# Reordering of the sliding-window query and gate projections, the gate steps and the step-merge lead in the per-layer schedule

A Trainium2 kernel in raw Bass, reviewed for correctness before it was run.

## The reference

~~~python
import jax, jax.numpy as jnp
from jax import lax
import numpy as np
D_MODEL = 1024
BATCH = 1
SEQ = 1024
DEPTH = 2
CHUNK = 64
N_META = 16
HEAD_DIM = 64
SB_HEADS = D_MODEL // 2 // HEAD_DIM
SWA_Q_HEADS = D_MODEL // 2 // HEAD_DIM
SWA_KV_HEADS = SWA_Q_HEADS // 4
SWA_GROUP = SWA_Q_HEADS // SWA_KV_HEADS
SWA_WINDOW = 128
WINDOW_CHUNKS = SWA_WINDOW // CHUNK
SB_BLOCK = 128
ROPE_THETA = 10000.0
NORM_EPS = 1e-6
SB_WIDTH = SB_HEADS * HEAD_DIM
SWA_Q_WIDTH = SWA_Q_HEADS * HEAD_DIM
SWA_KV_WIDTH = SWA_KV_HEADS * HEAD_DIM
D_MIX = SB_WIDTH + SWA_Q_WIDTH
D_IN = 4 * SB_WIDTH + 2 * SWA_Q_WIDTH + 2 * SWA_KV_WIDTH
kernel_name = "hybrid_stickbreak_swa_sink_meta"
def rmsnorm(x, g):
    xf = x.astype(jnp.float32)
    y = xf * lax.rsqrt(jnp.mean(xf * xf, axis=-1, keepdims=True) + NORM_EPS)
    return (y * g.astype(jnp.float32)).astype(x.dtype)
def rope(x, pos):
    half = HEAD_DIM // 2
    inv = jnp.power(ROPE_THETA, -jnp.arange(half, dtype=jnp.float32) / half)
    ang = pos.astype(jnp.float32)[:, None] * inv[None, :]
    cos = jnp.cos(ang)[None, :, None, :]
    sin = jnp.sin(ang)[None, :, None, :]
    xf = x.astype(jnp.float32)
    x1, x2 = xf[..., :half], xf[..., half:]
    return jnp.concatenate([x1 * cos - x2 * sin, x2 * cos + x1 * sin], axis=-1).astype(x.dtype)
def stick_breaking_attention(q, k, v):
    B, L = q.shape[0], q.shape[1]
    S = L - N_META
    scale = HEAD_DIM ** -0.5
    qf = q.astype(jnp.float32) * scale
    kf = k.astype(jnp.float32)
    vf = v.astype(jnp.float32)
    def block(q_start, nq):
        nk = q_start + nq
        z = jnp.einsum('bqhd,bkhd->bhqk', qf[:, q_start:nk], kf[:, :nk])
        t = q_start + jnp.arange(nq)
        s = jnp.arange(nk)
        causal = s[None, :] < t[:, None]
        log_beta = jax.nn.log_sigmoid(z)
        log_1m = jnp.where(causal, log_beta - z, 0.0)
        tail = lax.cumsum(log_1m, axis=3, reverse=True) - log_1m
        a = jnp.where(causal, jnp.exp(log_beta + tail), 0.0)
        return jnp.einsum('bhqk,bkhd->bqhd', a, vf[:, :nk])
    outs = [block(0, N_META)]
    outs += [block(N_META + i * SB_BLOCK, SB_BLOCK) for i in range(S // SB_BLOCK)]
    return jnp.concatenate(outs, axis=1).reshape(B, L, SB_WIDTH)
def _softmax_with_sink(logits, sink):
    sink_col = jnp.broadcast_to(sink, logits.shape[:-1] + (1,))
    return jax.nn.softmax(jnp.concatenate([logits, sink_col], axis=-1), axis=-1)[..., :-1]
def _band(xc):
    n = xc.shape[1]
    pad_tail = [(0, 0)] * (xc.ndim - 2)
    parts = [jnp.pad(xc, [(0, 0), (w, 0)] + pad_tail)[:, :n] for w in range(WINDOW_CHUNKS - 1, -1, -1)]
    return jnp.concatenate(parts, axis=2)
def sliding_window_gqa(q, k, v, sinks):
    B, L = q.shape[0], q.shape[1]
    S = L - N_META
    n = S // CHUNK
    scale = HEAD_DIM ** -0.5
    qf = q.astype(jnp.float32).reshape(B, L, SWA_KV_HEADS, SWA_GROUP, HEAD_DIM) * scale
    kf = k.astype(jnp.float32)
    vf = v.astype(jnp.float32)
    sink = sinks.astype(jnp.float32).reshape(SWA_KV_HEADS, SWA_GROUP)
    qm, qr = qf[:, :N_META], qf[:, N_META:]
    km, kr = kf[:, :N_META], kf[:, N_META:]
    vm, vr = vf[:, :N_META], vf[:, N_META:]
    s_mm = jnp.einsum('bqhgd,bkhd->bhgqk', qm, km)
    p_mm = _softmax_with_sink(s_mm, sink[None, :, :, None, None])
    o_m = jnp.einsum('bhgqk,bkhd->bqhgd', p_mm, vm)
    qc = qr.reshape(B, n, CHUNK, SWA_KV_HEADS, SWA_GROUP, HEAD_DIM)
    kb = _band(kr.reshape(B, n, CHUNK, SWA_KV_HEADS, HEAD_DIM))
    vb = _band(vr.reshape(B, n, CHUNK, SWA_KV_HEADS, HEAD_DIM))
    s_band = jnp.einsum('bnqhgd,bnkhd->bhgnqk', qc, kb)
    key_shift = WINDOW_CHUNKS - 1 - jnp.arange(WINDOW_CHUNKS * CHUNK) // CHUNK
    valid = jnp.arange(n)[:, None] >= key_shift[None, :]
    s_band = jnp.where(valid[:, None, :], s_band, -jnp.inf)
    s_meta = jnp.einsum('bnqhgd,bkhd->bhgnqk', qc, km)
    p = _softmax_with_sink(jnp.concatenate([s_meta, s_band], axis=-1),
                           sink[None, :, :, None, None, None])
    o_r = (jnp.einsum('bhgnqk,bkhd->bnqhgd', p[..., :N_META], vm)
           + jnp.einsum('bhgnqk,bnkhd->bnqhgd', p[..., N_META:], vb))
    o_r = o_r.reshape(B, S, SWA_KV_HEADS, SWA_GROUP, HEAD_DIM)
    return jnp.concatenate([o_m, o_r], axis=1).reshape(B, L, SWA_Q_WIDTH)
def hybrid_layer(h, pos, norm_g, w_in, w_out, sinks):
    B, L = h.shape[0], h.shape[1]
    u = rmsnorm(h, norm_g)
    proj = jnp.einsum('bld,de->ble', u, w_in)
    widths = [SB_WIDTH] * 4 + [SWA_Q_WIDTH, SWA_KV_WIDTH, SWA_KV_WIDTH, SWA_Q_WIDTH]
    splits = np.cumsum(widths)[:-1].tolist()
    sb_q, sb_k, sb_v, sb_g, sw_q, sw_k, sw_v, sw_g = jnp.split(proj, splits, axis=-1)
    sb_o = stick_breaking_attention(sb_q.reshape(B, L, SB_HEADS, HEAD_DIM),
                                    sb_k.reshape(B, L, SB_HEADS, HEAD_DIM),
                                    sb_v.reshape(B, L, SB_HEADS, HEAD_DIM))
    sb_o = sb_o * jax.nn.silu(sb_g.astype(jnp.float32))
    qr = rope(sw_q.reshape(B, L, SWA_Q_HEADS, HEAD_DIM), pos)
    kr = rope(sw_k.reshape(B, L, SWA_KV_HEADS, HEAD_DIM), pos)
    sw_o = sliding_window_gqa(qr, kr, sw_v.reshape(B, L, SWA_KV_HEADS, HEAD_DIM), sinks)
    sw_o = sw_o * jax.nn.silu(sw_g.astype(jnp.float32))
    mix = jnp.concatenate([sb_o, sw_o], axis=-1).astype(h.dtype)
    return h + jnp.einsum('ble,ed->bld', mix, w_out)
def setup_inputs(seed: int = 0) -> dict:
    key = jax.random.key(seed)
    ks = jax.random.split(key, 7)
    f32 = jnp.float32
    x = jax.random.normal(ks[0], (BATCH, SEQ, D_MODEL), f32)
    meta_tokens = jax.random.normal(ks[1], (N_META, D_MODEL), f32)
    norm_g = 1.0 + 0.02 * jax.random.normal(ks[2], (DEPTH, D_MODEL), f32)
    w_in = jax.random.normal(ks[3], (DEPTH, D_MODEL, D_IN), f32) * D_MODEL ** -0.5
    w_out = jax.random.normal(ks[4], (DEPTH, D_MIX, D_MODEL), f32) * D_MIX ** -0.5
    sinks = 0.5 * jax.random.normal(ks[5], (DEPTH, SWA_Q_HEADS), f32)
    final_norm_g = 1.0 + 0.02 * jax.random.normal(ks[6], (D_MODEL,), f32)
    return {"x": x, "meta_tokens": meta_tokens, "norm_g": norm_g, "w_in": w_in,
            "w_out": w_out, "sinks": sinks, "final_norm_g": final_norm_g}
def reference(x, meta_tokens, norm_g, w_in, w_out, sinks, final_norm_g):
    B = x.shape[0]
    meta = jnp.broadcast_to(meta_tokens.astype(x.dtype)[None], (B, N_META, D_MODEL))
    h = jnp.concatenate([meta, x], axis=1)
    pos = jnp.arange(h.shape[1], dtype=jnp.int32)
    for l in range(DEPTH):
        h = hybrid_layer(h, pos, norm_g[l], w_in[l], w_out[l], sinks[l])
    return rmsnorm(h, final_norm_g)[:, N_META:]
_drawn_inputs = setup_inputs
def setup_inputs(seed=0):
    import zlib
    import numpy as np
    out = dict(_drawn_inputs(seed))
    spreads = {}
    factors = {'norm_g': 4.528, 'sinks': 64.0, 'final_norm_g': 7.493}
    for name, (base, spread) in spreads.items():
        noise = np.random.default_rng([zlib.crc32(name.encode()), seed]).standard_normal(out[name].shape)
        drawn = base * np.exp(spread * noise) if base else spread * noise
        out[name] = __import__('jax').numpy.asarray(drawn.astype(out[name].dtype))
    for name, factor in factors.items():
        out[name] = (out[name] * factor).astype(out[name].dtype)
    return out
~~~

## The kernel before

This version passed the check below.

Parts that the change does not touch are left out, as marked.

~~~python
from contextlib import ExitStack
import numpy as np
import concourse.bass as bass
from concourse import mybir
F32 = mybir.dt.float32
F32R = mybir.dt.float32r
BF16 = mybir.dt.bfloat16
ACT = mybir.ActivationFunctionType
ALU = mybir.AluOpType
AX = mybir.AxisListType
DEPTH, D, SEQ, META = 2, 1024, 1024, 16
L = META + SEQ
HD = 64
PAIRS = 4
KT = D // 128
BLOCKS = 1 + SEQ // 128
DIN = 3328
SCALE = HD ** -0.5
EPS = 1e-6
MASKED = -1e30
CHUNKS = [(0, 352), (352, 344), (696, 344)]
CMAX = 352
IN_TILES = DIN // 128
TILES = IN_TILES + KT
Z_RING, T_RING, PT_RING, O_RING = 2, 2, 5, 2
P_RING = 4
def q_start(b):
    return 0 if b == 0 else META + 128 * (b - 1)
def n_queries(b):
    return META if b == 0 else 128
def chunk_of(token):
    return max(c for c in range(3) if CHUNKS[c][0] <= token)
def key_segments(b):
    nk = META + 128 * b
    n = -(-nk // 512)
    step = -(-nk // (8 * n)) * 8
    cuts = list(range(0, nk, step)) + [nk]
    return [(cuts[i], cuts[i + 1]) for i in reversed(range(len(cuts) - 1))]
def tile_order():
    order = []
    for p in range(PAIRS):
        v, q, k, g = ("v", p, 1024 + 128 * p), ("q", p, 128 * p), ("k", p, 512 + 128 * p), ("g", p, 1536 + 128 * p)
        order += [v, g, q, k] if p == 0 else [v, q, k, g]
    order += [("sk", 0, 2560), ("sv", 0, 2688), ("sq", 0, 2048)]
    for s in range(PAIRS):
        order += ([("sq", s + 1, 2048 + 64 * (s + 1))] if s + 1 < PAIRS else []) + [("sg", s, 2816 + 64 * s)]
    return order
ORDER = tile_order()
TILE_OF = {(kind, p): j for j, (kind, p, _) in enumerate(ORDER)}
WEIGHT = dict(Z=1.5, T=0.6, T_meta=0.4, AV=0.6, AV_meta=0.4, SZ=1.0, SD=0.3, ST=0.7, SAV=0.5, gate=0.0)
OUT_ORDER = [0, 2, 1, 3, 4, 5, 6, 7]
def layer_steps():
    def proj(kind, p):
        j = TILE_OF[kind, p]
        return [[("proj", j, c)] for c in range(2)] + [[("proj", j, 2)] + ([("split_w", j + 2)] if j + 2 < TILES else [])]
    def sb_unit(p):
        v, q, k, g = (proj(kind, p) for kind in "vqkg")
        v[2].append(("shift_v", p))
        q[0].append(("turn_v", p, 0))
        q[1] += [("turn_v", p, 1), ("turn_v", p, 2)]
        if p == 0:
            start = [("norm", 1, 0), ("high", 1, 0), ("low", 1, 0)] + v[0] + [("norm", 2, 0)] + g[0]
            start += [("high", 2, 0), ("low", 2, 0)]
            return [start, v[1] + g[1], v[2] + g[2]] + q + k
        return v + q + k + g
    def swa_start():
        k, v, q = proj("sk", 0), proj("sv", 0), proj("sq", 0)
        k[1].append(("rope_k", 0))
        k[2].append(("rope_k", 1))
        v[0].insert(0, ("rope_k", 2))
        q[1].append(("rope_q", 0, 0))
        q[2].append(("rope_q", 0, 1))
        q[0] += [("turn_sv", 0), ("turn_sv", 1)]
        q[1] += [("turn_sv", 2), ("turn_sv", 3), ("turn_sv", 4)]
        return k + v + q + [[("rope_q", 0, 2)]]
    def swa_unit(s):
        g = proj("sg", s)
        if s + 1 == PAIRS:
            return g + [[("split_mix", e)] for e in range(KT - 1)]
        q = proj("sq", s + 1)
        q[1].append(("rope_q", s + 1, 0))
        q[2].append(("rope_q", s + 1, 1))
        g[0].insert(0, ("rope_q", s + 1, 2))
        return q + g
    def lagged(turn, value):
        for step in value:
            waiting.append(step)
        return turn + [waiting.pop(0) for _ in range(len(waiting) - len(value))]
    def sb_attention(p):
        scores = [[("Z", p, b, i) for i in range(len(key_segments(b)))] for b in range(BLOCKS)]
        out = scores[0] + scores[1]
        for b in range(BLOCKS):
            values = []
            for n in range(-(-b // 4)):
                tiles = tuple(range(1 + 4 * n, min(5 + 4 * n, b + 1)))
                turns = [("T", p, b, 0, tiles), ("T", p, b, 1, tiles)]
                values += [turns[:1], turns[1:] + lagged([], [("AV", p, b, tiles, n == 0)])]
            values.append(lagged([("T_meta", p, b)], [("AV_meta", p, b)]))
            ahead = scores[b + 1] if 1 <= b and b + 1 < BLOCKS else []
            for i, part in enumerate(values):
                out += ahead[-(-i * len(ahead) // len(values)):-(-(i + 1) * len(ahead) // len(values))] + part
        return [(WEIGHT[step[0]], step) for step in out]
    def swa_attention(s):
        out = []
        if s == 0:
            out += [("SZ", 0, 0), ("SZ", 0, 1), ("SD", 0, 0), ("SZ", 0, 2), ("SD", 0, 1)]
        for b in range(BLOCKS):
            n = s * BLOCKS + b
            if n + 3 < PAIRS * BLOCKS:
                out.append(("SZ",) + divmod(n + 3, BLOCKS))
            out += lagged([("ST", s, b)], [("SAV", s, b)])
            if b == 0 and s:
                out.append(("gate", s - 1))
            if n + 2 < PAIRS * BLOCKS:
                out.append(("SD",) + divmod(n + 2, BLOCKS))
        if s + 1 == PAIRS:
            out += lagged([], []) + [("gate", s)]
        return [(WEIGHT[step[0]], step) for step in out]
    def merge(weighted, fill, lead):
        total, at, n, out = sum(w for w, _ in weighted), 0.0, 0, []
        for w, step in weighted:
            out.append(step)
            at += w
            while n < len(fill) and (n + lead) * total <= at * len(fill):
                out += fill[n]
                n += 1
        for rest in fill[n:]:
            out += rest
        return out
    waiting = []
    flat = lambda tasks: [step for task in tasks for step in task]
    steps = [("split_w", 0), ("split_w", 1)] + flat(sb_unit(0))
    for p in range(PAIRS):
        fill = sb_unit(p + 1) if p + 1 < PAIRS else swa_start()
        steps += merge(sb_attention(p), fill, 0.5)
    for s in range(PAIRS):
        steps += merge(swa_attention(s), swa_unit(s), 0.2)
    steps.append(("split_mix", KT - 1))
    outs = [(i, c) for i in range(KT - 2) for c in range(3)] + [(i, c) for c in range(3) for i in (KT - 2, KT - 1)]
    waiting_sum = []
    for i, c in outs:
        j = IN_TILES + i
        steps += [("proj", j, c), ("square", i, c)]
        waiting_sum.append(("sum", i, c))
        keep = 0 if i == KT - 1 else 1
        while len(waiting_sum) > keep:
            step = waiting_sum.pop(0)
            steps += [step] if step[1] else []
        if c == 2 and j + 2 < TILES:
            steps.append(("split_w", j + 2))
        if (i, c) == (KT - 2, 1):
            steps += [("norm", 0, 1), ("high", 0, 1)]
        if (i, c) == (KT - 1, 1):
            steps.append(("low", 0, 1))
    return steps
STEPS = layer_steps()
def ring_uses():
    proj, z, turn, pt, av = {}, {}, {}, {}, {}
    np_, nz, nt, npt, nav = 0, 0, 0, 0, 0
    pt_left = {}
    proj_read, turn_read, pt_filled = [], [], []
    copies, v_parts = 0, 0
    h_at, sum_at = {}, {}
    for step in STEPS:
        kind = step[0]
        if kind == "proj":
            proj[step] = np_
            np_ += 1
            if step[1] >= IN_TILES:
                h_at[step[1] - IN_TILES, step[2]] = len(h_at) + 1
                proj_read.append(("h_ready", len(h_at)))
            else:
                tile, p, _ = ORDER[step[1]]
                e = p + PAIRS if tile == "sg" else p
                name = "g_in" if tile in ("g", "sg") else tile + "_in"
                proj_read.append((name, 3 * e + step[2] + 1))
        elif kind == "sum":
            sum_at[step[1:]] = len(sum_at) + 1
        elif kind == "Z":
            z[step] = nz
            nz += 2
        elif kind == "SZ":
            z[step] = nz
            nz += 1
        elif kind in ("T", "T_meta", "ST", "turn_v", "turn_sv"):
            turn[step] = nt
            nt += 1
            if kind in ("turn_v", "turn_sv"):
                v_parts += 2 if step == ("turn_sv", 4) else 1
                turn_read.append(("v_turned", v_parts))
            else:
                copies += 2 if kind == "ST" and step[2] else 1
                turn_read.append(("pt_in", copies))
                pt_filled.append(copies)
            if kind in ("T", "T_meta", "ST"):
                key = (kind, step[1], step[2], step[4] if kind == "T" else None)
                pt[key + ((step[3],) if kind == "T" else (0,))] = npt
                npt += 1
        elif kind in ("AV", "AV_meta", "SAV"):
            av[step] = nav
            if kind == "AV":
                for h in range(2):
                    pt_left[pt[("T", step[1], step[2], step[3], h)]] = nav
            else:
                pt_left[pt[("T_meta" if kind == "AV_meta" else "ST", step[1], step[2], None, 0)]] = nav
            nav += 1
    totals = dict(proj=np_, z=nz, turn=nt, pt=copies, av=nav)
    return proj, z, turn, pt, av, pt_left, proj_read, turn_read, pt_filled, h_at, sum_at, totals
(PROJ_AT, Z_AT, TURN_AT, PT_AT, AV_AT, PT_LEFT, PROJ_READ, TURN_READ, PT_FILLED, H_AT, SUM_AT,
 PER_LAYER) = ring_uses()
LAST_BLOCK = [max(b for b in range(BLOCKS) if q_start(b) < a + width) for a, width in CHUNKS]
LAST_TURN = {}
for step_ in STEPS:
    if step_[0] == "T_meta":
        LAST_TURN[step_[1] * BLOCKS + step_[2]] = TURN_AT[step_]
    if step_[0] == "ST":
        LAST_TURN[(PAIRS + step_[1]) * BLOCKS + step_[2]] = TURN_AT[step_]
SCANS = sum(len(key_segments(b)) for b in range(BLOCKS))
def scans_until(p, b):
    return Z_AT["Z", p, b, len(key_segments(b)) - 1] // 2 + 1
def swa_columns(b):
    if b == 0:
        return 0, META, META
    if b == 1:
        return 128, META, 128 + META
    return 128, 64 + META, 192 + META
OUT_BY_ACT = 4
OUT_COPIES = [(i + 1 + min(i + 1, OUT_BY_ACT), max(0, i + 1 - OUT_BY_ACT)) for i in range(BLOCKS - 1)]
V_A, V_META, V_B = 0, 8, 18
DVE_LINKS = 2 * 3 * (1 + PAIRS) + 4 * PAIRS * BLOCKS
def landed(j):
    return sum(16 * (3 if i >= IN_TILES else 2 if ORDER[i][0] in ("sq", "sg") else 1) for i in range(j % 2, j + 1, 2))
class Tally:
    def __init__(self, sem, per_layer, before=0):
        self.sem, self.per_layer, self.before = sem, per_layer, before
    def at(self, l, k):
        return l * self.per_layer + (self.before + k)
class Chain:
    def __init__(self, eng, sem, per_layer):
        self.eng, self.sem, self.per_layer, self.k, self.l = eng, sem, per_layer, 0, 0
    def link(self, ins):
        ins.then_inc(self.sem, 1)
        self.k += 1
        self.eng.wait_ge(self.sem, self.l * self.per_layer + self.k)
def build(nc, x, meta, params, w_in, w_out, ident_d, rope_d, stick_d, window_d, out, h_spill):
    with ExitStack() as ctx:
        def sb(name, shape, dt=F32):
            return ctx.enter_context(nc.sbuf_tensor(name, shape, dt))
        def sem(name):
            return ctx.enter_context(nc.semaphore(name))
        X = sb("X", [128, KT, L])
        UH, UL = sb("UH", [128, KT, L], F32R), sb("UL", [128, KT, L], F32R)
        mix = sb("mix", [128, KT, L])
        w_raw = sb("w_raw", [128, 2, KT, 128])
        WH, WL = sb("WH", [128, 2, KT, 128], F32R), sb("WL", [128, 2, KT, 128], F32R)
        vT = sb("vT", [128, L + 1])
        dvT = sb("dvT", [128, L])
        kv_pad = sb("kv_pad", [128, 2, L])
        Vn = sb("Vn", [128, 25, 128])
        PT = sb("PT", [128, PT_RING, 512])
        v_end = sb("v_end", [128, 2, BLOCKS])
        ident, ones = sb("ident", [128, 128]), sb("ones", [128, 128])
        identb = sb("identb", [128, 128], BF16)
        cosT, sinT = sb("cosT", [128, L]), sb("sinT", [128, L])
        stick = sb("stick", [128, 512])
        windowb = sb("windowb", [128, 704], BF16)
        par = sb("par", [128, 16])
        nsink = sb("nsink", [128, 8])
        eps = sb("eps", [128, 1])
        small = sb("small", [128, P_RING, 16])
        psum = ctx.enter_context(nc.psum_tensor("psum", [128, 8, 512], F32))
        banks = [psum[:, i, :] for i in range(8)]
        proj_bank, z_bank, t_bank, o_bank = banks[0:2], psum[:, 2:4, :], banks[4:6], banks[6:8]
        n = PER_LAYER
        ident_in, consts_in, window_in = sem("ident_in"), sem("consts_in"), sem("window_in")
        x_in = [sem(f"x_in{i}") for i in range(BLOCKS)]
        consts_made, pad_made = sem("consts_made"), sem("pad_made")
        in_turned, in_copied_a, in_copied_v = sem("in_turned"), sem("in_copied_a"), sem("in_copied_v")
        in_squared = sem("in_squared")
        out_turned, out_ready_a, out_ready_v = sem("out_turned"), sem("out_ready_a"), sem("out_ready_v")
        out_stored = sem("out_stored")
        par_in = Tally(sem("par_in"), 16)
        w_landed = [Tally(sem(f"w_landed{i}"), landed(TILES - 2 + i)) for i in range(2)]
        wh_made = Tally(sem("wh_made"), TILES)
        wl_made = Tally(sem("wl_made"), TILES, 2)
        h_ready = Tally(sem("h_ready"), KT * 3, KT * 3)
        spilled = Tally(sem("spilled"), 16 * KT)
        h_back = [Tally(sem(f"h_back{t}"), 16) for t in range(KT)]
        proj_full = Tally(sem("proj_full"), n["proj"])
        squared, summed = Tally(sem("squared"), 3 * KT), Tally(sem("summed"), len(SUM_AT), len(SUM_AT))
        norm_full, rooted = Tally(sem("norm_full"), 3), Tally(sem("rooted"), 3)
        refined = Tally(sem("refined"), 1 + 3 * 3)
        u_scaled = Tally(sem("u_scaled"), 3 * KT)
        uh_made, ul_made_v, ul_made_g = Tally(sem("uh_made"), 6), Tally(sem("ul_made_v"), 3), Tally(sem("ul_made_g"), 3)
        q_in, k_in, v_in = (Tally(sem(s), 3 * PAIRS) for s in ("q_in", "k_in", "v_in"))
        g_act, g_in = (Tally(sem(s), 6 * PAIRS) for s in ("g_act", "g_in"))
        v_shifted = Tally(sem("v_shifted"), 2 * PAIRS)
        sk_in, sv_in, sq_in = Tally(sem("sk_in"), 3), Tally(sem("sv_in"), 3), Tally(sem("sq_in"), 3 * PAIRS)
        sk_roped, sq_roped = Tally(sem("sk_roped"), 6), Tally(sem("sq_roped"), 3 * PAIRS)
        turned = Tally(sem("turned"), n["turn"])
        v_turned = Tally(sem("v_turned"), 3 * PAIRS + 6)
        z_full, z_read = Tally(sem("z_full"), n["z"]), Tally(sem("z_read"), n["z"])
        scanned = [Tally(sem(f"scanned{h}"), SCANS * PAIRS) for h in range(2)]
        pt_in = Tally(sem("pt_in"), n["pt"])
        av_done = Tally(sem("av_done"), n["av"])
        gated = Tally(sem("gated"), PAIRS)
        o_done = Tally(sem("o_done"), 2 * PAIRS * BLOCKS)
        peaked = Tally(sem("peaked"), PAIRS * BLOCKS)
        sink_exp = Tally(sem("sink_exp"), PAIRS * BLOCKS)
        weighed = Tally(sem("weighed"), PAIRS * BLOCKS)
        mh_made, ml_made = Tally(sem("mh_made"), KT), Tally(sem("ml_made"), KT - 1)
        ml_last = Tally(sem("ml_last"), 1)
        dve_order = sem("dve_order")
        readers = dict(h_ready=h_ready, q_in=q_in, k_in=k_in, v_in=v_in,
                       g_in=g_in, sk_in=sk_in, sv_in=sv_in, sq_in=sq_in, v_turned=v_turned, pt_in=pt_in)
        def w_parts(l, j):
            raw = w_raw[:, j % 2, :, :]
            if j < IN_TILES:
                kind, _, c = ORDER[j]
                if kind in ("sq", "sg"):
                    return [(raw[:, :, 64 * i:64 * i + 64],
                             w_in[l:l + 1, :, c + 256 * i:c + 256 * i + 64].rearrange("a (k p) n -> p (a k) n", p=128))
                            for i in range(2)]
                return [(raw, w_in[l:l + 1, :, c:c + 128].rearrange("a (k p) n -> p (a k) n", p=128))]
            c = OUT_ORDER[j - IN_TILES] * 128
            w = w_out[l:l + 1, :, c:c + 128]
            return [(raw[:, 0:PAIRS, :], w[:, 0:512, :].rearrange("a (k p) n -> p (a k) n", p=128))] + [
                (raw[64 * i:64 * i + 64, PAIRS:KT, :],
                 w[:, 512 + 256 * i:768 + 256 * i, :].rearrange("a (k p) n -> p (a k) n", p=64)) for i in range(2)]
        def weights(p, b, h):
            return X[:, 4 + 2 * ((p * BLOCKS + b) % 2) + h, :]
        def window_weights(s, b):
            turn, w = (s * BLOCKS + b) % P_RING, swa_columns(b)[2]
            start = turn // 2 * (L // 2)
            return X[:, 4 + 2 * (turn % 2):6 + 2 * (turn % 2), start:start + w]
        def chunk_uses(c):
            return slice(CHUNKS[c][0], CHUNKS[c][0] + CHUNKS[c][1])
        def squared_chunk(c):
# ... lines 339 to 390 left out
        def _(pe):
# ... lines 392 to 413 left out
            for l in range(DEPTH):
# ... lines 415 to 426 left out
                def project(step):
# ... lines 428 to 436 left out
                    for k in range(KT):
                        if j == IN_TILES and c == 0:
                            pe.wait_ge(mh_made.sem, mh_made.at(l, k + 1))
                            if k < KT - 1:
# ... lines 441 to 443 left out
                        for u in (UH, UL):
                            pe.matmul(bank[:, 0:width], WH[:, j % 2, k, :], u[:, k, chunk_uses(c)],
                                      start=(k == 0 and u is UH), stop=False)
                        if k == 0 and c == 0 and j:
                            pe.wait_ge(wl_made.sem, wl_made.at(l, j + 1))
                        if c or j:
# ... lines 450 to 518 left out
                def stick_values(step):
# ... lines 520 to 523 left out
                    for i, t in enumerate(tiles):
                        for h in range(2):
                            ins = pe.matmul(o[64 * h:64 * h + 64, 0:nq], Vn[:, 9 * (p % 2) + t, 64 * h:64 * h + 64],
                                            PT[:, slots[h] % PT_RING, i * nq:(i + 1) * nq],
                                            start=(first and i == 0), stop=False)
                    ins.then_inc(av_done.sem, 1)
                def stick_meta_values(step):
# ... lines 531 to 563 left out
                def window_turn(step):
# ... lines 565 to 567 left out
                    for h in range(2):
                        P = window_weights(s, b)[:, h, :]
# ... lines 570 to 591 left out
                for step in STEPS:
                    kind = step[0]
                    if kind == "norm":
                        norm(l, step[1], step[2])
                    elif kind == "proj":
                        project(step)
                    elif kind == "turn_v":
# ... lines 599 to 632 left out
        def _(act):
# ... lines 634 to 664 left out
            for l in range(DEPTH):
# ... lines 666 to 675 left out
                def project(step):
# ... lines 677 to 685 left out
                    if kind == "v":
                        if c == 0 and p > 0:
                            act.wait_ge(v_shifted.sem, v_shifted.at(l, 2 * p))
                        ins = act.activation(vT[:, 1 + CHUNKS[c][0]:1 + CHUNKS[c][0] + width], src, ACT.Copy)
# ... lines 690 to 697 left out
                    elif kind == "g":
                        ins = act.activation(mix[:, p, chunk_uses(c)], src, ACT.Sigmoid)
                        ins.then_inc(g_act.sem, 1)
                        return
                    elif kind == "sg":
                        if c == 0:
                            act.wait_ge(z_full.sem, z_full.at(l, Z_AT["SZ", 0, 0]))
# ... lines 705 to 713 left out
                    elif kind == "sv":
                        act.wait_ge(sk_roped.sem, sk_roped.at(l, 6))
                        ins = act.activation(vT[:, 1 + CHUNKS[c][0]:1 + CHUNKS[c][0] + width], src, ACT.Copy)
                        ins.then_inc(sv_in.sem, 1)
                    elif kind == "sq":
                        before = ("Z", PAIRS - 1, 0, 0) if p == 0 else ("SZ", 0, 0) if p == 1 else ("SZ", p - 1, 0)
                        act.wait_ge(z_full.sem, z_full.at(l, Z_AT[before]))
                        ins = act.activation(X[:, p % 2, chunk_uses(c)], src, ACT.Copy)
                        ins.then_inc(sq_in.sem, 1)
# ... lines 723 to 754 left out
                def stick_scores(step):
                    _, p, b, i = step
                    g = p * BLOCKS + b
                    if i == 0 and g >= 2:
                        act.wait_ge(turned.sem, turned.at(l, LAST_TURN[g - 2] + 1))
                    elif g == 0:
# ... lines 761 to 774 left out
                def window_scores(step):
                    _, s, b = step
                    act.wait_ge(turned.sem, turned.at(l, LAST_TURN[(PAIRS + s) * BLOCKS + b - (2 if s == 0 and b < 2 else P_RING)] + 1))
                    act.wait_ge(peaked.sem, peaked.at(l, s * BLOCKS + b + 1))
                    use, nq, w = Z_AT[step], n_queries(b), swa_columns(b)[2]
# ... lines 780 to 786 left out
                    ins.then_inc(z_read.sem, 1)
                def split_mix(e):
                    if e == 0:
                        act.wait_ge(proj_full.sem, proj_full.at(l, PROJ_AT["proj", IN_TILES - 1, 2] + 1))
                    act.wait_ge(o_done.sem, o_done.at(l, (e + 1) * BLOCKS))
                    if e >= PAIRS:
                        act.wait_ge(gated.sem, gated.at(l, e - PAIRS + 1))
                    act.activation(UH[:, e, :], mix[:, e, :], ACT.Copy).then_inc(mh_made.sem, 1)
                for step in STEPS:
# ... lines 796 to 800 left out
                    elif kind == "square":
                        square(step)
                    elif kind == "proj":
                        project(step)
                    elif kind == "turn_v":
# ... lines 806 to 818 left out
                    elif kind == "ST":
# ... lines 820 to 822 left out
                        copy_turned(step, ("ST", s, b, None, 0), parts)
                    elif kind == "split_mix":
                        split_mix(step[1])
            root(DEPTH, 1, 0)
            root(DEPTH, 2, 0)
# ... lines 828 to 835 left out
        def _(dve):
# ... lines 837 to 890 left out
            for l in range(DEPTH):
# ... lines 892 to 894 left out
                def split_w(j):
                    dve.wait_ge(w_landed[j % 2].sem, w_landed[j % 2].at(l, landed(j)))
                    if j >= 2:
                        dve.wait_ge(proj_full.sem, proj_full.at(l, PROJ_AT["proj", j - 2, 2] + 1))
                    dve.wait_ge(wl_made.sem, wl_made.at(l, j - 1))
                    dve.tensor_copy(WH[:, j % 2, :, :], w_raw[:, j % 2, :, :]).then_inc(wh_made.sem, 1)
                def sum_squares(step):
                    _, i, c = step
                    dve.wait_ge(squared.sem, squared.at(l, H_AT[i, c]))
                    if i == 1:
                        before = mix[:, OUT_ORDER[0], chunk_uses(c)]
                    else:
                        before = dvT[:, chunk_uses(c)]
                        dve.wait_ge(summed.sem, summed.at(l, SUM_AT[i - 1, c]))
                    dve.tensor_tensor(dvT[:, chunk_uses(c)], before, mix[:, OUT_ORDER[i], chunk_uses(c)], ALU.add)\
                        .then_inc(summed.sem, 1)
                def project(step):
# ... lines 912 to 922 left out
                    if kind == "k":
# ... lines 924 to 929 left out
                        ins.then_inc(k_in.sem, 1)
                    elif kind in ("g", "sg"):
                        dve.wait_ge(g_act.sem, g_act.at(l, 3 * (p if kind == "g" else PAIRS + p) + c + 1))
                        gate = mix[:, p, chunk_uses(c)] if kind == "g" else X[:, 2 + p % 2, chunk_uses(c)]
                        if kind == "g":
                            ins = dve.tensor_tensor(gate, src, gate, ALU.mult)
                        else:
                            ins = dve.scalar_tensor_tensor(out=gate, in0=gate, scalar=1.0, in1=src,
                                                           op0=ALU.add, op1=ALU.mult)
                        ins.then_inc(g_in.sem, 1)
# ... lines 940 to 959 left out
                def stick_scan(step):
# ... lines 961 to 964 left out
                    for h in range(2):
                        dve.wait_ge(z_read.sem, z_read.at(l, use + h + 1))
                        P = weights(p, b, h)
# ... lines 968 to 998 left out
                def window_weigh(step):
# ... lines 1000 to 1006 left out
                    P = window_weights(s, b)[0:nq]
# ... lines 1008 to 1015 left out
                def gate_window(s):
# ... lines 1017 to 1019 left out
                    dve.scalar_tensor_tensor(out=o, in0=o, scalar=0.5, in1=X[:, 2 + s % 2, :],
                                             op0=ALU.mult, op1=ALU.mult).then_inc(gated.sem, 1)
                def split_mix(e):
                    if e < KT - 1:
                        return
# ... lines 1025 to 1030 left out
                for step in STEPS:
# ... lines 1032 to 1038 left out
                    elif kind == "sum":
                        sum_squares(step)
                    elif kind == "proj":
                        project(step)
                    elif kind == "shift_v":
                        shift_v(step[1])
                    elif kind == "rope_k":
# ... lines 1046 to 1049 left out
                        rope(c, vT[:, 1 + CHUNKS[c][0]:1 + CHUNKS[c][0] + CHUNKS[c][1]],
                             [(slice(64 * h, 64 * h + 64), kv_pad[:, h, chunk_uses(c)]) for h in range(2)], sk_roped)
                    elif kind == "rope_q":
                        _, s, c = step
                        dve.wait_ge(sq_in.sem, sq_in.at(l, 3 * s + c + 1))
# ... lines 1055 to 1063 left out
                    elif kind == "SAV":
                        window_out(step)
                    elif kind == "gate":
                        gate_window(step[1])
                    elif kind == "split_mix":
                        split_mix(step[1])
                assert chain.k == DVE_LINKS, f"dve links {chain.k}"
            norm(DEPTH, 1, 0)
# ... lines 1072 to 1077 left out
        def _(pool):
# ... lines 1079 to 1090 left out
            for l in range(DEPTH):
                for step in STEPS:
                    if step[0] == "low":
                        low(l, step[1], step[2])
                    elif step[0] == "split_mix" and step[1] < KT - 1:
                        e = step[1]
                        pool.wait_ge(mh_made.sem, mh_made.at(l, e + 1))
# ... lines 1098 to 1105 left out
def kernel(x, meta_tokens, norm_g, w_in, w_out, sinks, final_norm_g):
# ... lines 1107 to 1111 left out
    rope_tables = np.stack([np.tile(np.cos(ang), (4, 1)), np.tile(np.concatenate([np.sin(ang), -np.sin(ang)]), (2, 1))]).astype(np.float32)
# ... lines 1113 to 1132 left out
    aps = [nc.dram_tensor("in_" + k, a.shape, F32, kind="ExternalInput").ap() for k, a in arrays.items()]
    out = nc.dram_tensor("out", (SEQ, D), F32, kind="ExternalOutput").ap()
    spill = nc.dram_tensor("h_spill", (128, KT, L), F32, kind="Internal").ap()
# ... lines 1136 to 1139 left out
~~~

## The change

The change spreads the sliding-window projections differently over the four window-attention units. Each unit still projects the next unit's queries, but the gate projection `sg` of a unit now runs one unit later, and the last unit takes both remaining gates. The gating multiply follows its own gate projection instead of sitting at block 0 of the next unit. The weight-tile order is permuted to match, and the first unit starts its smaller fill earlier through a negative merge lead.

~~~diff
--- before.py
+++ after.py
@@ -42,9 +42,12 @@
         v, q, k, g = ("v", p, 1024 + 128 * p), ("q", p, 128 * p), ("k", p, 512 + 128 * p), ("g", p, 1536 + 128 * p)
         order += [v, g, q, k] if p == 0 else [v, q, k, g]
     order += [("sk", 0, 2560), ("sv", 0, 2688), ("sq", 0, 2048)]
     for s in range(PAIRS):
-        order += ([("sq", s + 1, 2048 + 64 * (s + 1))] if s + 1 < PAIRS else []) + [("sg", s, 2816 + 64 * s)]
+        order += [("sq", s + 1, 2048 + 64 * (s + 1))] if s + 1 < PAIRS else [("sg", s - 1, 2816 + 64 * (s - 1))]
+        if s:
+            g = s if s + 1 == PAIRS else s - 1
+            order.append(("sg", g, 2816 + 64 * g))
     return order
 ORDER = tile_order()
 TILE_OF = {(kind, p): j for j, (kind, p, _) in enumerate(ORDER)}
 WEIGHT = dict(Z=1.5, T=0.6, T_meta=0.4, AV=0.6, AV_meta=0.4, SZ=1.0, SD=0.3, ST=0.7, SAV=0.5, gate=0.0)
@@ -73,15 +76,20 @@
         q[0] += [("turn_sv", 0), ("turn_sv", 1)]
         q[1] += [("turn_sv", 2), ("turn_sv", 3), ("turn_sv", 4)]
         return k + v + q + [[("rope_q", 0, 2)]]
     def swa_unit(s):
-        g = proj("sg", s)
         if s + 1 == PAIRS:
-            return g + [[("split_mix", e)] for e in range(KT - 1)]
+            before, g = proj("sg", s - 1), proj("sg", s)
+            before[2].append(("gate", s - 1))
+            return before + g + [[("split_mix", e)] for e in range(KT - 1)]
         q = proj("sq", s + 1)
         q[1].append(("rope_q", s + 1, 0))
         q[2].append(("rope_q", s + 1, 1))
+        if s == 0:
+            return q + [[("rope_q", s + 1, 2)]]
+        g = proj("sg", s - 1)
         g[0].insert(0, ("rope_q", s + 1, 2))
+        g[2].append(("gate", s - 1))
         return q + g
     def lagged(turn, value):
         for step in value:
             waiting.append(step)
@@ -108,14 +116,12 @@
             n = s * BLOCKS + b
             if n + 3 < PAIRS * BLOCKS:
                 out.append(("SZ",) + divmod(n + 3, BLOCKS))
             out += lagged([("ST", s, b)], [("SAV", s, b)])
-            if b == 0 and s:
-                out.append(("gate", s - 1))
             if n + 2 < PAIRS * BLOCKS:
                 out.append(("SD",) + divmod(n + 2, BLOCKS))
         if s + 1 == PAIRS:
-            out += lagged([], []) + [("gate", s)]
+            out += lagged([], [])
         return [(WEIGHT[step[0]], step) for step in out]
     def merge(weighted, fill, lead):
         total, at, n, out = sum(w for w, _ in weighted), 0.0, 0, []
         for w, step in weighted:
@@ -133,10 +139,10 @@
     for p in range(PAIRS):
         fill = sb_unit(p + 1) if p + 1 < PAIRS else swa_start()
         steps += merge(sb_attention(p), fill, 0.5)
     for s in range(PAIRS):
-        steps += merge(swa_attention(s), swa_unit(s), 0.2)
-    steps.append(("split_mix", KT - 1))
+        steps += merge(swa_attention(s), swa_unit(s), 0.2 if s else -1.2)
+    steps += [("gate", PAIRS - 1), ("split_mix", KT - 1)]
     outs = [(i, c) for i in range(KT - 2) for c in range(3)] + [(i, c) for c in range(3) for i in (KT - 2, KT - 1)]
     waiting_sum = []
     for i, c in outs:
         j = IN_TILES + i
~~~

## The check

The check is the build for the chip, then a run in the instruction-level simulator with its race detector on. The run must end, and the outputs must be finite and agree with the reference within bounds. The ways it can end:

A. it passes
B. a data race: two accesses to the same memory (SBUF, PSUM or DRAM) that nothing orders, a PSUM bank conflict among them
C. a semaphore race: a wait that different increments can meet, or an increment or clear that is not ordered with a wait and can change what the wait sees
D. deadlock or hang: instructions wait on each other for ever, whether the build finds the cycle, the simulator stops, or the run times out
E. NaN or inf turns up in an output or on the way
F. wrong values: finite, but they differ from the reference by more than the check allows
G. a read of memory that was never written or still holds another tile's data, or an access out of bounds
H. the build refuses the kernel: no space, an operand or instruction that the hardware rules do not allow, or a check of the builder such as low-precision accumulation
I. the chip stops the program with an error

## The review, before the run

The arithmetic is untouched; only the order of steps moves. The risks are ring positions, waits on later steps, and the reused planes of `X`.

**Tile order against step order.** Tiles 16 to 25 become sk, sv, sq0, sq1, sq2, sg0, sq3, sg1, sg2, sg3. The units emit sq1; sq2, sg0; sq3, sg1; sg2, sg3, which is the same sequence. `("split_w", j + 2)` therefore still precedes tile j+2. Positions 18 to 25 all hold two-DMA kinds, so `landed(j)` is unchanged. sg3 is still tile `IN_TILES - 1`, so the `split_mix(0)` wait before overwriting `UH` still covers the last input projection.

**PSUM projection banks.** `PROJ_AT` and `PROJ_READ` are recomputed from `STEPS`. The reader counts `3 * e + step[2] + 1` need sq and sg each in ascending order, and they are. For sg, DVE waits on `g_act` before reading the bank, so `g_in` covers both readers.

**Query planes `X[:, p % 2]`.** sq2 waits for `Z_AT["SZ", 1, 0]` and sq3 for `Z_AT["SZ", 2, 0]`. Those scores are emitted at block 6 of units 0 and 1, before the projections in units 1 and 2. sq1 waits for every stick Z, all issued before SZ(0,0).

**Lead -1.2 in unit 0.** The total weight is 26.0 and the fill has 4 tasks. Tasks 0 and 1 land after SZ(0,0), task 2 at weight 5.2, and `rope_q(1, 2)` at 11.7. SZ(1,0) comes near 18.5, so PE does not wait on a rope whose projection lies behind it. SZ(1,0) to SZ(1,2) reach only token 272, inside chunk 0. The two early projections reuse banks read by sq0 chunks 1 and 2, which are already emitted.

**Gate planes `X[:, 2 + s % 2]`.** sg2 overwrites the plane read by gate(0), and sg3 the plane read by gate(1). gate(0) is in unit 1, gate(1) in unit 2, and both writers are in unit 3. A hidden `gated` wait of the old form remains satisfiable. Without one, bank reuse still orders them, since PE waits on `g_in` increments that DVE issues after those gates.

**Gate against window output.** SAV lags by one turn, so SAV(s-1, 8) falls at block 0 of unit s. In units 1 and 2 the gate is fill task 5 of 6. Unit 3 is tighter: total 19.4 with 13 fill tasks puts gate(2) at weight 3.28. SAV(2,8) is reached at 2.2 and the gate is emitted at 3.5, so it is later. gate(3) follows the whole merge, after SAV(3,8) and sg3.

**Gate against its own projection.** This place deserves the least trust. DVE now writes the last `X` gate chunk and reads the plane with at most `split_w` between. The engine's own order does not make that read safe, as the Trainium skill's VectorE page on DRAIN states. It needs a `g_in` wait in `gate_window`, whose three opening lines are hidden. Three lines fit an `o_done` wait, a `g_in` wait and the definition of `o`. The old gate also read data that DVE itself had written.

**split_mix and deadlock.** `split_mix(4..6)` wait for gates 0 to 2. These are emitted at or before fill task 2 of unit 3, while the splits are tasks 10 to 12. `split_mix(7)` follows gate(3). Every visible cross-engine wait points at an earlier step or at the same step.

**Reloading h into `X`.** The DMA lines are hidden. The final users of planes 2 and 3 are still gate(2) and gate(3). gate(2) keeps its place after `split_w(26)` and before tile 25's projection, so any old interleaving with weight loads still works.

**Counts.** Projections, ropes, gates and `DVE_LINKS` per layer are unchanged, so layer 1 offsets hold. Numerics are identical, and no new memory is read.

Chances: A 86%, B 6%, C 1%, D 4%, E 0.5%, F 1.5%, G 0.5%, H 0.3%, I 0.2%.

Forecast: A

## The result

The version passed the check. It also gave the right result on a Trainium2 chip.

## An earlier try

An earlier version of this change deadlocked:

~~~text
DeadlockException: Deadlock detected!
simulate(): machine quiescent with 14 timeline(s) still parked — deadlock:
  core 0 I-11063: parked on SemWait { wait: SyncWait { sync_type: semaphore, id: 168, ant_name: Some("peaked"), wait_mode: sem_ge_imm, wait_value: Some(10), wait_reg: None }, receive_overhead_ns: 8 }
  core 0 I-11064: parked on DeviceAcquire { device: Engine { engine: Activation, component: WAIT_STAGE }, role: OTHER, parts: DeviceParts { mask: 65535, mode: 0 } }
  core 0 I-11065: parked on DeviceAcquire { device: Engine { engine: Activation, component: WAIT_STAGE }, role: OTHER, parts: DeviceParts { mask: 65535, mode: 0 } }
  core 0 I-11067: parked on DeviceAcquire { device: Engine { engine: Activation, component: WAIT_STAGE }, role: OTHER, parts: DeviceParts { mask: 65535, mode: 0 } }
  core 0 I-133: parked on SemWait { wait: SyncWait { sync_type: semaphore, id: 126, ant_name: Some("wl_made"), wait_mode: sem_ge_imm, wait_value: Some(25), wait_reg: None }, receive_overhead_ns: 0 }
  core 0 I-13581: parked on SemWait { wait: SyncWait { sync_type: semaphore, id: 160, ant_name: Some("z_full"), wait_mode: sem_ge_imm, wait_value: Some(130), wait_reg: None }, receive_overhead_ns: 7 }
[cut]
~~~

From that version to this one:

~~~diff
--- before.py
+++ after.py
@@ -134,19 +134,19 @@
             out += rest
         return out
     waiting = []
     flat = lambda tasks: [step for task in tasks for step in task]
     steps = [("split_w", 0), ("split_w", 1)] + flat(sb_unit(0))
     for p in range(PAIRS):
         fill = sb_unit(p + 1) if p + 1 < PAIRS else swa_start()
         steps += merge(sb_attention(p), fill, 0.5)
     for s in range(PAIRS):
-        steps += merge(swa_attention(s), swa_unit(s), 0.2)
+        steps += merge(swa_attention(s), swa_unit(s), 0.2 if s else -1.2)
     steps += [("gate", PAIRS - 1), ("split_mix", KT - 1)]
     outs = [(i, c) for i in range(KT - 2) for c in range(3)] + [(i, c) for c in range(3) for i in (KT - 2, KT - 1)]
     waiting_sum = []
     for i, c in outs:
         j = IN_TILES + i
         steps += [("proj", j, c), ("square", i, c)]
         waiting_sum.append(("sum", i, c))
         keep = 0 if i == KT - 1 else 1
         while len(waiting_sum) > keep:
~~~

## Which parts matter

Each of these was run through the same check:

- the change without its part at lines 46 to 46 (from `order += ([("sq", s + 1, 2048 + 64 * (s + 1))] if s + 1 < PAIRS else [`) of the kernel before: failed with a data race ("RaceCondition: Single-core race (core 0) / WRITE(w_raw) without proper synchronization with prior op READ(w_raw) which is Pool instruction #35, but this WRITE is only synchronized with Pool instructions through #34. The current op is SDMA packets on HWDGE queue of SP (qSPDynamicHW) engines 0,1,2,3,4,5,6,7,8,9,10,11,12,13,14,15 (#48 on engine 0). / Prior Instruction I-15936 :  PL TensorTensor wait:S[w_landed0]>=240 out=[dt.float32r@WL_set:[[2048, 128], [1, 1024]]] in=[dt.float32@w_raw_set:[[2048, 128], [1, 1024]], dt.float32@WH_set:[[2048, 128], [1, 1024]")
- the change without its part at lines 77 to 79 (from `g = proj("sg", s)`) of the kernel before: deadlocked ("DeadlockException: Deadlock detected! / simulate(): machine quiescent with 47 timeline(s) still parked — deadlock: /   core 0 I-11142: parked on SemWait { wait: SyncWait { sync_type: semaphore, id: 168, ant_name: Some("peaked"), wait_mode: sem_ge_imm, wait_value: Some(32), wait_reg: None }, receive_overhead_ns: 8 }")

## Why

**Where the first-unit query rope lands.** The earlier try decides this place. Unit 0 now has four fill tasks, and the last is `[("rope_q", s + 1, 2)]`. `merge` emits task n once `(n + lead) * total <= at * len(fill)`. With a total of 26.0 and lead 0.2, that task needs weight 3.2 / 4 × 26 = 20.8.

`SZ(1, 0)` follows weight 18.5 and ends at 19.5. `ST(0, 6)`, the lagged `SAV(0, 5)` and `SD(0, 8)` bring the count to 20.2, 20.7 and 21.0. In code order `SZ(1, 0)` therefore stood before the rope of chunk 2.

The parked waits agree. There are 15 scans per pair, so stick-breaking takes 4 × 15 × 2 = 120 score slots. `SZ(1, 0)` is slot 129, and `z_full` at 130 is its completion. ACT's `peaked` wait at 10 is `s * BLOCKS + b + 1` for s = 1, b = 0. It stands in `window_scores`, whose `Z_AT[step]` takes only `Z` and `SZ` keys, so it waits for the peak of that same score.

The reading that fits is a cycle. PE's scores for unit 1 wait for every rope chunk. DVE waits for those scores before it reaches the last rope. PE's wait and the score-peak code are left out, so the two ends are inferred.

With lead -1.2 the rope task needs 1.8 / 4 × 26 = 11.7, well before 18.5. By this arithmetic any lead up to about -0.15 puts the rope first; other leads were not run.

**Weight tiles.** `ORDER` must match the order in which `STEPS` projects. Weight waits are counts by tile number, such as `wl_made.at(l, j - 1)`. With line 46 left as it was, sg0 is tile 20 and sq2 is tile 21, yet sq2 is projected first. Its `("split_w", j + 2)` then emits the split of tile 23 before that of tile 22.

The race report names a Pool read that waits for `w_landed0` at 240. Counting `landed` over even tiles gives 144 to tile 16, then 176, 208 and 240 at tile 22. The write into `w_raw` was ordered only through Pool instruction #34, and the read was #35.

That fits a count met by tile 23 while tile 22 was still unread. The Pool and load lines are left out. In the final version the two orders agree from sk to sg3.

**Every gate projected once.** DVE waits for `g_act.at(l, 3 * (p if kind == "g" else PAIRS + p) + c + 1)`. With lines 77 to 79 left as they were, unit 3 projects only sg3, and sg2 and `gate(2)` vanish. For sg3 chunk 0 the wait is 22, but without sg2 the layer makes at most 7 × 3 = 21 increments.

That projection is emitted straight after `SZ(3, 3)`, whose peak is number 31. DVE stops there, and `peaked` at 32, the value for (3, 4), is never reached. That is the reported wait.

**Gates against window output.** `gate(2)` is emitted at weight 3.5 of unit 3, after `SAV(2, 8)` at 2.2. `gate(3)` follows the whole merge and precedes `("split_mix", KT - 1)`. A gate emitted before its last `SAV` would multiply an unfinished block or hang on a wait; not run.

**Not settled.** The opening of `gate_window`, PE's score waits, the SP loads and the reload into `X` are left out. The pass says they hold, but not which line holds each.

## On a chip

The version did run on a Trainium2 chip with the right result. That does not settle every timing, and nothing shown says whether the new order is faster. The skill's VectorE page reports stale same-engine reads where no semaphore stands between writer and reader, and says that one intervening VectorE instruction removed them. `split_w` stands between each gate's last projected chunk and its read; whether `gate_window` also waits on a semaphore is in lines that are left out.

## The review in hindsight

The forecast was right. The step that decided it was the lead count: "`rope_q(1, 2)` at 11.7. SZ(1,0) comes near 18.5". The earlier try differs only in the lead and hangs with that order reversed. The tile-order comparison and the check that every gate is projected are also the places where the two partial versions failed.

One supporting remark was weak: "SZ(1,0) to SZ(1,2) reach only token 272, inside chunk 0." It suggests that those scores need only the first rope chunk. With lead 0.2 the ropes of chunks 0 and 1 were emitted at about 7.8 and 14.3, before `SZ(1, 0)`, and the program still hung. That reach therefore gave no protection. The wait itself is in lines left out, and the conclusion did not need the remark.

Another remark was wrong: gate(2) did not keep its place before tile 25's projection. In the old order chunk 0 of sg3 was emitted after `SZ(3, 3)` at weight 1.0 of unit 3, and gate(2) only after `SAV(2, 8)` at 2.2. No run shown turned on this.

The place named as least trusted, the gate read after its own projection, caused no failure in any run.

## What to carry to other kernels

When fill tasks are spread through a schedule by weight, changing their number can move every task, so recompute each position and compare it with its first consumer in code order. When waits are counts indexed by tile or head, the table that numbers the tiles and the list that issues them must be permuted together. A partial edit showed up as a data race in one run and as an unreachable count in another.
